# A change to a kernel

A Trainium2 kernel in Tile for eight cores. Each change is traced through the code before it is run; then its result is given, and at the end why.

## The inputs

From the reference program:

~~~python
D_MODEL = 2048
BATCH = 1
SEQ = 256
DEPTH = 1
CHUNK = 64
NORM_EPS = 1e-6
RWKV_HEAD_DIM = 64
RWKV_HEADS = D_MODEL // RWKV_HEAD_DIM
RWKV_DECAY_LORA = 96
RWKV_AAA_LORA = 96
RWKV_GATE_LORA = 256
RWKV_GN_EPS = 64e-5
GDN_HEAD_DIM = 128
GDN_HEADS = D_MODEL // GDN_HEAD_DIM
GDN_CONV = 4
D_FF = -(-8 * D_MODEL // (3 * 256)) * 256
RWKV_SPLITS = (D_MODEL, D_MODEL, D_MODEL, RWKV_DECAY_LORA, RWKV_AAA_LORA, RWKV_GATE_LORA)
RWKV_COLS = sum(RWKV_SPLITS)
IN_SPLITS = (RWKV_COLS, 3 * D_MODEL, D_MODEL, GDN_HEADS, GDN_HEADS, D_MODEL, D_MODEL)
IN_COLS = sum(IN_SPLITS)
kernel_name = 'hybrid_rwkv7_gdn_sandwich_block'
_drawn_inputs = setup_float32
def setup_float32(seed: int = 0) -> dict:
    key = jax.random.key(0)
    ks = jax.random.split(key, 26)
    L, D = DEPTH, D_MODEL
    nrm = lambda kk, shape, s: s * jax.random.normal(kk, shape, jnp.float32)
    gain = lambda kk, shape: 1.0 + nrm(kk, shape, 0.05)
    dt = jnp.exp(jax.random.uniform(ks[21], (L, GDN_HEADS), jnp.float32, math.log(1e-3), math.log(1e-1)))
    return {
        'x': nrm(ks[0], (BATCH, SEQ, D), 1.0),
        'norm_mix_pre': gain(ks[1], (L, D)),
        'norm_mix_post': gain(ks[2], (L, D)),
        'norm_ffn_pre': gain(ks[3], (L, D)),
        'norm_ffn_post': gain(ks[4], (L, D)),
        'w_in': nrm(ks[5], (L, D, IN_COLS), D ** -0.5),
        'rwkv_mix': jax.random.uniform(ks[6], (L, RWKV_COLS), jnp.float32),
        'rwkv_w0': jnp.linspace(-5.0, 1.0, D, dtype=jnp.float32)[None, :] + nrm(ks[7], (L, D), 0.1),
        'rwkv_w2': nrm(ks[8], (L, RWKV_DECAY_LORA, D), 0.1 * RWKV_DECAY_LORA ** -0.5),
        'rwkv_a0': nrm(ks[9], (L, D), 0.1),
        'rwkv_a2': nrm(ks[10], (L, RWKV_AAA_LORA, D), 0.1 * RWKV_AAA_LORA ** -0.5),
        'rwkv_g2': nrm(ks[11], (L, RWKV_GATE_LORA, D), RWKV_GATE_LORA ** -0.5),
        'rwkv_k_k': 0.85 + nrm(ks[12], (L, D), 0.05),
        'rwkv_k_a': gain(ks[13], (L, D)),
        'rwkv_r_k': nrm(ks[14], (L, RWKV_HEADS, RWKV_HEAD_DIM), 0.1),
        'rwkv_ln_w': gain(ks[15], (L, D)),
        'rwkv_ln_b': nrm(ks[16], (L, D), 0.02),
        'gdn_conv_w': nrm(ks[17], (L, GDN_CONV, 3 * D), GDN_CONV ** -0.5),
        'gdn_a_log': jnp.log(jax.random.uniform(ks[18], (L, GDN_HEADS), jnp.float32, 1.0, 16.0)),
        'gdn_dt_bias': dt + jnp.log(-jnp.expm1(-dt)),
        'gdn_norm_w': gain(ks[19], (L, GDN_HEAD_DIM)),
        'w_out': nrm(ks[20], (L, D, D), D ** -0.5),
        'ffn_w_gate': nrm(ks[22], (L, D, D_FF), D ** -0.5),
        'ffn_w_up': nrm(ks[23], (L, D, D_FF), D ** -0.5),
        'ffn_w_down': nrm(ks[24], (L, D_FF, D), D_FF ** -0.5),
    }
def setup_float32(seed=0):
    import zlib
    import numpy as np
    out = dict(_drawn_inputs(seed))
    spreads = {}
    factors = {'rwkv_w2': 8.0, 'rwkv_k_k': 4.411, 'rwkv_ln_b': 5.102}
    for name, (base, spread) in spreads.items():
        noise = np.random.default_rng([zlib.crc32(name.encode()), seed]).standard_normal(out[name].shape)
        drawn = base * np.exp(spread * noise) if base else spread * noise
        out[name] = jnp.asarray(drawn.astype(out[name].dtype))
    for name, factor in factors.items():
        out[name] = (out[name] * factor).astype(out[name].dtype)
    return out
def setup_inputs():
    return {k: jnp.asarray(v).astype(jnp.bfloat16) for k, v in setup_float32(0).items()}
~~~

## The kernel

This version passes the check below. Parts that the changes do not touch are left out, as marked.

~~~python
import numpy as np
import ml_dtypes
import concourse.bass as bass
from concourse import mybir
from concourse.kernels.custom_comms import mesh
BF = mybir.dt.bfloat16
F32 = mybir.dt.float32
U16 = mybir.dt.uint16
A = mybir.ActivationFunctionType
M = mybir.AluOpType
AXL = mybir.AxisListType
G8 = [list(range(8))]
AX = ("core_a", "core_b", "hbm")
D = 2048
KC = 16
CDEC = -0.5 * float(np.exp(-0.5))
def input_shard_spec():
    s = {}
    for n in ["rwkv_w0", "rwkv_a0", "rwkv_k_k", "rwkv_k_a", "rwkv_ln_w", "rwkv_ln_b",
              "gdn_a_log", "gdn_dt_bias", "norm_mix_post", "norm_ffn_post"]:
        s[n] = (None, AX)
    s["rwkv_r_k"] = (None, AX, None)
    for n in ["rwkv_w2", "rwkv_a2", "rwkv_g2", "w_out", "ffn_w_gate", "ffn_w_up", "ffn_w_down"]:
        s[n] = (None, None, AX)
    return s
# ... lines 26 to 45 left out
def kernel(tc, ins, outs):
    nc = tc.nc
    V, S, P, T = nc.vector, nc.scalar, nc.gpsimd, nc.tensor
    SP = nc.sync
# ... lines 50 to 53 left out
    with ExitStack() as es:
        cp = es.enter_context(tc.sbuf_pool(name="const", bufs=1))
        wp = es.enter_context(tc.sbuf_pool(name="wts", bufs=1))
        kp = es.enter_context(tc.sbuf_pool(name="keep", bufs=1))
# ... lines 58 to 61 left out
        def proj_ps():
            return pj.tile([128, 512], F32, name="proj", tag="proj")
        def sc_ps(t=None):
            if t is None:
                t = "AB"[sc_ps.n % 2]
                sc_ps.n += 1
            return ps.tile([128, 512], F32, name="sc" + t, tag="sc" + t)
        sc_ps.n = 0
        def tr_ps():
            return pt.tile([128, 1024], BF, name="tr", tag="tr")
        def sm_ps():
            return pm.tile([128, 512], F32, name="sm", tag="sm")
        es_rec = ExitStack()
        cur = [es_rec.enter_context(tc.sbuf_pool(name="rec", bufs=1))]
        def sb(shape, dt, name, tag=None, bufs=None):
            return cur[0].tile(shape, dt, name=name, tag=tag or name, bufs=bufs)
        def fl(ap):
            n = len(ap.shape)
            if n == 3:
                return ap.rearrange("p a b -> p (a b)")
            if n == 4:
                return ap.rearrange("p a b c -> p (a b c)")
            return ap
        def run(*gens):
            gens = list(gens)
            while gens:
                for g in list(gens):
                    try:
                        next(g)
                    except StopIteration:
                        gens.remove(g)
        st_ = {}
        BG = []
        def pump(n=1):
            for _ in range(n):
                for g in list(BG):
                    if next(g, StopIteration) is StopIteration:
                        BG.remove(g)
        def chain(*gens):
            for g in gens:
                yield from g
# ... lines 103 to 105 left out
        mk = cp.tile([128, len(names), 128], BF, name="mk")
        idt = cp.tile([128, 128], BF, name="idt")
        ident = idt[:]
        x_tm = sb([128, 2, 2048], BF, "x_tm", tag="xm")
        rowsA = cp.tile([16, 128], BF, name="rowsA")
        neghalf = cp.tile([128, 16], F32, name="neghalf")
        epst = cp.tile([128, 1], F32, name="epst")
        ones1 = cp.tile([128, 1], BF, name="ones1")
        mf = cp.tile([128, 2, 128], F32, name="mf")
        rowsB = cp.tile([10, 128], BF, name="rowsB")
        rowm = cp.tile([1, 448], BF, name="rowm")
        mix3 = cp.tile([3, 256], BF, name="mix3")
        vec = cp.tile([128, 20], F32, name="vec")
        MK = {n: mk[:, i, :] for i, n in enumerate(names)}
        identf, trif = mf[:, 0, :], mf[:, 1, :]
        wlo = wp.tile([128, KC, 60], BF, name="wlo")
        xn = sb([128, KC, 256], BF, "xn")
        xss = sb([128, 2], F32, "xss")
        vecA = cp.tile([128, 16], F32, name="vecA")
        rowsC = cp.tile([21, 128], BF, name="rowsC")
        agb = cp.tile([128, 2, 2], BF, name="agb")
        cvr = cp.tile([4, 3, 256], BF, name="cvr")
# ... lines 128 to 130 left out
        rst = cp.tile([128, 4, 128], BF, name="rst")
        pq = sb([128, 3, 2, 259], BF, "pq")
        w13 = kp.tile([128, 3, 256], BF, name="w13")
        xt0 = kp.tile([128, 2048], BF, name="xt0")
        xo = kp.tile([128, 2, 256], BF, name="xo")
        RZ = [sb([128, 5, 4, 128], BF, "RZ%d" % g) for g in range(2)]
        def wtile(name):
            wtile.n += 1
            return wp.tile([128, KC, 256], BF, name=name, tag="w%d" % ((wtile.n - 1) % 7))
        wtile.n = 0
        def wload(name, c0, w=None):
            if w is None:
                w = wtile(name)
            SP.dma_start(out=w[:], in_=w_in[:, :, bass.ds(pid_s * 256 + c0, 256)])
            return w
        def rsq(src, n, scale, eps, name, dt=F32):
            t = sb([128, n], F32, name + "_t")
            V.tensor_scalar(t[:], src, scale, eps, M.mult, M.add)
            r = sb([128, n], dt, name + "_r")
            P.tensor_tensor(r[:], t[:], neghalf[:, 0:n], M.pow)
            return r
        def rsqA(src, n, scale, eps, name):
            t = sb([128, n], F32, name + "_t")
            S.activation(t[:], src, A.Sqrt, scale=scale, bias=eps)
            r = sb([128, n], F32, name + "_r")
            V.reciprocal(r[:], t[:])
            return r
# ... lines 158 to 160 left out
        with tc.manual_schedule():
# ... lines 162 to 167 left out
            actw = cp.tile([128, 1], F32, name="actw")
# ... lines 169 to 208 left out
            tps = [tr_ps(), pj.tile([128, 1024], BF, name="xtp", tag="proj"), pj.tile([128, 1024], BF, name="xtp", tag="proj"),
                   ps.tile([128, 1024], BF, name="xtp", tag="scA")]
# ... lines 211 to 242 left out
            MM = sb([128, 2, 4, 2, 2, 128], BF, "MM", tag="xm")
            MKT = MM[:, 0]
            MBT = MM[:, 1]
# ... lines 246 to 254 left out
        def proj_g(res, w, c0=0, m0=128, m1=128, c1=128, step=8):
            pp = proj_ps()
            res.append(pp)
            n = 0
            for m, (c, w_) in enumerate(((c0, m0), (c1, m1))):
                for k in range(KC):
                    T.matmul(pp[0:w_, m * 256:(m + 1) * 256], w[:, k, c:c + w_], xn[:, k, :], start=k == 0, stop=k == KC - 1)
                    n += 1
                    if n % step == 0:
                        yield
        def proj(w, c0=0, m0=128, m1=128, c1=128):
            res = []
            for _ in proj_g(res, w, c0, m0, m1, c1):
                pump()
            return res[0]
        def shiftmix(out, src, np_, mc, oc):
            S.activation(out[0:np_, :], src[0:np_, :], A.Identity, scale=oc[0:np_])
            V.scalar_tensor_tensor(out[0:np_, 1:256], src[0:np_, 0:255], mc[0:np_], out[0:np_, 1:256], M.mult, M.add)
        def shiftmix2(dst, src, i0, di):
            for j in range(2):
                S.activation(dst[:, j, :], src[:, j * 256:(j + 1) * 256], A.Identity, scale=omm[:, i0 + di * j:i0 + di * j + 1])
            for j in range(2):
                V.scalar_tensor_tensor(dst[:, j, 1:256], src[:, j * 256:j * 256 + 255], vec[:, i0 + di * j:i0 + di * j + 1], dst[:, j, 1:256], M.mult, M.add)
        def col(i, src=None):
            return (src or vec)[:, i:i + 1]
        es_lo.close()
        hwall = [kp.tile([128, 8, 256], BF, name="hwall%d" % c) for c in range(2)]
        mall = [kp.tile([128, 8, 256], BF, name="mall%d" % c) for c in range(2)]
        ssa = [kp.tile([128, 8, 1], F32, name="ssa%d" % c) for c in range(2)]
        ss2a = [kp.tile([128, 8, 1], F32, name="ss2a%d" % c) for c in range(2)]
# ... lines 285 to 287 left out
        def ag(dst, src, cc=cc, sems=sems_a):
            s_ = sems.pop(0)
            cc.remote_dma_broadcast_einops(dst, src, remote_sem=s_, repeat="R p f -> S p R f")
            cc.wait_inc(s_, 16, acquire=[dst])
        wk = wload("wk", 2048, wk_)
        w2a2 = wp.tile([96, 2, 256], BF, name="w2a2")
        SP.dma_start(out=w2a2[:, 0, :], in_=ins["rwkv_w2"][0])
        SP.dma_start(out=w2a2[:, 1, :], in_=ins["rwkv_a2"][0])
        wr = wload("wr", 0)
        wv = wload("wv", 4096)
        g2 = wp.tile([128, 2, 256], BF, name="g2")
        SP.dma_start(out=g2[:], in_=ins["rwkv_g2"][0].rearrange("(k p) c -> p k c", p=128))
# ... lines 300 to 326 left out
        cvw = cp.tile([128, 24], F32, name="cvw")
        V.tensor_copy(cvw[:], trc[:, 0:24])
        dg = kp.tile([128, 24, 128], BF, name="dg", tag="dgx")
        def gproj(g, w):
            res = []
            yield from proj_g(res, w)
            S.activation(pq[:, g, :, 3:259], res[0][:].rearrange("p (h t) -> p h t", h=2), A.Identity)
            for i in range(g * 8, g * 8 + 8):
                V.tensor_scalar(dg[:, i, :], ident, cvw[:, i:i + 1], None, M.mult)
        def conv(g, nm):
            cps = sc_ps()
            for h in range(2):
                for tap in range(4):
                    T.matmul(cps[:, h * 256:(h + 1) * 256], dg[:, (g * 2 + h) * 4 + tap, :], pq[:, g, h, tap:tap + 256], start=tap == 0, stop=tap == 3)
            t_ = sb([128, 512], BF, "tsil", bufs=2)
            S.activation(t_[:], cps[:], A.Tanh, scale=0.5)
            s2 = sb([128, 2, 256], BF, "s2" + nm)
            V.scalar_tensor_tensor(fl(s2[:]), t_[:], 1.0, cps[:], M.add, M.mult)
            return s2
# ... lines 346 to 360 left out
        omm = cp.tile([128, 20], F32, name="omm")
        V.tensor_scalar(omm[:], vec[:], -1.0, 1.0, M.mult, M.add)
        hv = cp.tile([128, 4], F32, name="hv")
        V.tensor_scalar(hv[:], vec[:, 0:4], 0.5, None, M.mult)
        nvec = cp.tile([128, 10], F32, name="nvec")
        V.tensor_scalar(nvec[:], vec[:, 0:10], -1.0, None, M.mult)
        blkrk = cp.tile([128, 2, 128], BF, name="blkrk")
# ... lines 368 to 422 left out
        QK = sb([128, 4, 128], BF, "QK")
        Xb = sb([128, 4, 128], BF, "Xb")
        Kd = sb([128, 2, 128], BF, "Kd")
        def gdn_scores():
# ... lines 427 to 441 left out
            GB = sc_ps()
# ... lines 443 to 478 left out
            NT = sb([128, 4, 128], BF, "NT")
# ... lines 480 to 489 left out
        def gdn_tok():
# ... lines 491 to 504 left out
            for h in range(2):
                T.transpose(tgv[:, (4 + h) * 128:(5 + h) * 128], kh[:, h, 0:128], ident)
            for q in range(4):
                S.activation(Xb[:, q, :], tgv[:, q * 128:(q + 1) * 128], A.Identity, scale=beh[:, q // 2, q % 2:q % 2 + 1])
# ... lines 509 to 511 left out
        def levels(g):
            tg = "A" if g == 0 else "B"
            gs = slice(g * 4, g * 4 + 4)
            Tc, Yc = T0[:, gs, :], Y0[:, gs, :]
            for li, b in enumerate((2, 4, 8, 16, 32)):
                def half(ap, w):
                    return ap.rearrange("p (n w b) -> p n w b", w=2, b=b)[:, :, w, :]
                def half4(ap, w):
                    return ap.rearrange("p q (n w b) -> p q n w b", w=2, b=b)[:, :, :, w, :]
                def ps4(t):
                    return t[:, 0:256].rearrange("p (q n b) -> p q n b", q=4, b=b)
                R = RZ[g % 2][:, li]
                p1 = sc_ps(tg)
                for q in range(4):
                    T.matmul(p1[:, q * 64:(q + 1) * 64], Nn[:, g * 4 + q, :], half(Yc[:, q, :], 1), start=True, stop=True)
                V.copy_predicated(half4(R, 1), half(MK["u%d" % b], 1).unsqueeze(1).to_broadcast([128, 4, 64 // b, b]).bitcast(U16), ps4(p1))
                yield
                p3 = sc_ps(tg)
                for q in range(4):
                    T.matmul(p3[:, q * 64:(q + 1) * 64], Tc[:, q, :], half(R[:, q, :], 1), start=True, stop=True)
                p2 = sc_ps(tg)
                for q in range(4):
                    T.matmul(p2[:, q * 64:(q + 1) * 64], R[:, q, :], half(Tc[:, q, :], 0), start=True, stop=True)
                S.activation(half4(Yc, 1), ps4(p3), A.Identity)
                if g < 2:
                    S.activation(half4(Tc, 0), ps4(p2), A.Identity)
                else:
                    V.tensor_copy(half4(Tc, 0), ps4(p2))
                if g == 2:
                    P.tensor_copy(R, ident.unsqueeze(1).to_broadcast([128, 4, 128]))
                yield
            p1 = sc_ps(tg)
            for q in range(4):
                T.matmul(p1[0:64, q * 64:(q + 1) * 64], Nn[64:128, g * 4 + q, 0:64], Yc[64:128, q, 64:128], start=True, stop=True)
            R6 = sb([64, 4, 64], BF, "R6%d" % g)
            S.activation(fl(R6[:]), p1[0:64, 0:256], A.Identity)
            yield
            p3 = sc_ps(tg)
            for q in range(4):
                T.matmul(p3[0:64, q * 64:(q + 1) * 64], Tc[0:64, q, 0:64], R6[:, q, :], start=True, stop=True)
            V.tensor_copy(Yc[0:64, :, 64:128], p3[0:64, 0:256].rearrange("p (q t) -> p q t", q=4))
            yield
        run(gdn_scores())
        BG += [levels(2), gdn_tok()]
        pk = proj(wk)
# ... lines 557 to 565 left out
        for j in range(2):
            S.activation(sqk[:, j, :], k_[:, j, :], A.Square, scale=col(KK + j))
        sm1 = sm_ps()
        for tt in range(2):
            for j in range(2):
# ... lines 571 to 577 left out
        vecC = cp.tile([128, 21], F32, name="vecC")
        S.activation(vecC[:], trc[:, 0:21], A.Identity)
        LNW, LNB, GNW = 0, 2, 20
        wff = vecC[:, 4:20]
        rnb = sc_ps()
        for tt in range(2):
            for j in range(2):
                o = (tt * 2 + j) * 2
                T.matmul(rnb[:, (j * 2 + tt) * 128:(j * 2 + tt + 1) * 128], fl(rne[:, o:o + 2, :]), ident,
                         start=True, stop=True)
        kkh = sb([128, 4, 128], BF, "kkh")
        V.tensor_tensor(fl(kkh[:]), fl(kk_[:]), rnb[:], M.mult)
        RA = sb([128, 2, 2, 2, 128], BF, "RA")
# ... lines 591 to 607 left out
        def mask_bc(i, n):
            return mk[:, i, :].unsqueeze(1).to_broadcast([128, n, 128]).bitcast(U16)
        iLE, iGT, iL1, iU1 = (names.index(n_) for n_ in ("le", "gt", "l1", "u1"))
        def hsel(t, c, h2):
            return t[:, c * 4:c * 4 + 4, :].rearrange("p (j h) t -> p h j t", h=2)[:, h2]
        def scores(c, tg):
            for h2 in range(2):
                hp = slice(h2 * 64, h2 * 64 + 64)
                pn = sc_ps(tg)
                for j in range(2):
                    T.matmul(pn[:, j * 128:(j + 1) * 128], RA[hp, j, c, 1, :], Bt_[hp, j, c, :], start=True, stop=True)
                pb = sc_ps(tg)
                for j in range(2):
                    T.matmul(pb[:, j * 256:(j + 1) * 256], Bt_[hp, j, c, :], RA[hp, j, c, :, :].rearrange("p w t -> p (w t)"), start=True, stop=True)
                yield
                pn4 = pn[:, 0:256].rearrange("p (j t) -> p j t", j=2)
                V.copy_predicated(hsel(Nn, c, h2), mask_bc(iGT, 2), pn4)
                V.copy_predicated(hsel(T0, c, h2), mask_bc(iL1, 2), pn4)
                pb4 = pb[:].rearrange("p (j w t) -> p j w t", j=2, w=2)
                V.copy_predicated(hsel(Y0, c, h2), mask_bc(iU1, 2), pb4[:, :, 1, :])
                V.copy_predicated(MBT[:, :, c, 0, :].rearrange("p (j h) t -> p h j t", h=2)[:, h2], mask_bc(iLE, 2), pb4[:, :, 0, :])
        def scores_k(c, tg):
            for h2 in range(2):
                hp = slice(h2 * 64, h2 * 64 + 64)
                pkk = sc_ps(tg)
                for j in range(2):
                    T.matmul(pkk[:, j * 256:(j + 1) * 256], Kt_[hp, j, c, :], RA[hp, j, c, :, :].rearrange("p w t -> p (w t)"), start=True, stop=True)
                yield
                for j in range(2):
                    V.copy_predicated(MKT[:, j * 2 + h2, c, :, :].rearrange("p w t -> p (w t)"), mk[:, iLE:iLE + 2, :].rearrange("p w t -> p (w t)").bitcast(U16),
                                      pkk[:, j * 256:(j + 1) * 256])
        def vside():
# ... lines 640 to 645 left out
            for c in range(2):
                for j in range(2):
                    T.transpose(tv[:, (c * 2 + j) * 128:(c * 2 + j + 1) * 128], v_[:, j, c * 128:(c + 1) * 128], ident)
            Vt = st_["Vt"] = sb([128, 2, 256], BF, "Vt")
            S.activation(fl(Vt[:]), tv[:, 0:512], A.Identity)
            yield
            tk = tr_ps()
            for i, t_ in enumerate((Kt_, Bt_)):
                for j in range(2):
                    T.transpose(tk[:, (i * 2 + j) * 128:(i * 2 + j + 1) * 128], t_[:, j, 0, :], ident)
            KBt = st_["KBt"] = sb([128, 2, 256], BF, "KBt")
            S.activation(fl(KBt[:]), tk[:, 0:512], A.Identity)
# ... lines 658 to 674 left out
        def gate_g(w, nm, dst, c):
            pp = proj_ps()
            for m in range(2):
                for k in range(KC):
                    T.matmul(pp[:, m * 128:(m + 1) * 128], w[:, k, m * 128:(m + 1) * 128], xn[:, k, c * 128:(c + 1) * 128], start=k == 0, stop=k == KC - 1)
                    if k % 8 == 7 and (m, k) != (1, KC - 1):
                        yield
            t_ = sb([128, 2, 128], BF, "tg" + nm, tag="tsil", bufs=2)
            S.activation(fl(t_[:]), pp[:, 0:256], A.Tanh, scale=0.5)
            cs = slice(c * 128, (c + 1) * 128)
            src = pp[:, 0:256].rearrange("p (j t) -> p j t", j=2) if nm == "z" else dst[:, :, cs]
            V.scalar_tensor_tensor(dst[:, :, cs], t_[:], 1.0, src, M.add, M.mult)
            yield
        def gate(w, nm, dst, c):
            run(gate_g(w, nm, dst, c))
        def rw_x(c):
            xp = sc_ps("A")
            for j in range(2):
                if c == 1:
                    T.matmul(xp[:, j * 128:(j + 1) * 128], RA[:, j, 1, 1, :], S0p[:, j, :], start=True, stop=False, skip_group_check=True)
                for h2 in range(2):
                    h = j * 2 + h2
                    T.matmul(xp[:, h * 64:(h + 1) * 64], MKT[:, h, c, 1, :], Vt[:, c, h * 64:(h + 1) * 64], start=c == 0, stop=True, skip_group_check=True)
            Xs = st_["Xs%d" % c] = sb([128, 256], BF, "Xs", bufs=2)
            S.activation(Xs[:], xp[:, 0:256], A.Identity)
            yield
        def rw_out(c):
            Xs = st_["Xs%d" % c]
            tg = "AB"[c]
            up = sc_ps(tg)
            yp = sc_ps(tg)
            for j in range(2):
                if c == 1:
                    T.matmul(yp[:, j * 128:(j + 1) * 128], RA[:, j, 1, 0, :], S0p[:, j, :], start=j == 0, stop=False, skip_group_check=True)
                for h2 in range(2):
                    h = j * 2 + h2
                    hs = slice(h * 64, (h + 1) * 64)
                    T.matmul(yp[:, hs], MKT[:, h, c, 0, :], Vt[:, c, hs], start=c == 0 and h == 0, stop=False, skip_group_check=True)
            for h in range(4):
                T.matmul(up[:, h * 64:(h + 1) * 64], Y0[:, c * 4 + h, :], Xs[:, h * 64:(h + 1) * 64], start=True, stop=True)
            U_ = sb([128, 256], BF, "U_", bufs=2)
            S.activation(U_[:], up[:, 0:256], A.Identity)
            yield
            for h in range(4):
                hs = slice(h * 64, (h + 1) * 64)
                T.matmul(yp[:, hs], MBT[:, h, c, 0, :], U_[:, hs], start=False, stop=True, skip_group_check=True)
            bs = sb([128, 4, 6], F32, "bs", bufs=2)
            st = sb([128, 4, 2], F32, "st", bufs=2)
            for h in range(4):
                V.bn_stats(bs[:, h, :], yp[:, h * 64:(h + 1) * 64])
            for h in range(4):
                V.bn_aggr(st[:, h, :], bs[:, h, :])
            rs = rsq(st[:, :, 1], 4, 1.0, 64e-5, "gn%d" % c)
            yc = sb([128, 4, 64], F32, "yc")
            V.tensor_tensor(yc[:], yp[:, 0:256].rearrange("p (h t) -> p h t", h=4), st[:, :, 0:1].to_broadcast([128, 4, 64]), M.subtract)
            if c == 0:
                sps = sc_ps(tg)
                for j in range(2):
                    js = slice(j * 128, (j + 1) * 128)
                    T.matmul(sps[:, js], KBt[:, 0, js], Vt[:, 0, js], start=True, stop=False)
                    T.matmul(sps[:, js], KBt[:, 1, js], U_[:, js], start=False, stop=True)
                for j in range(2):
                    V.scalar_tensor_tensor(S0p[:, j, :], sps[:, j * 128:(j + 1) * 128], scl[:, j:j + 1], MK["blk"], M.mult, M.mult)
            yield
            yn = sb([128, 4, 64], BF, "yn", bufs=2)
            V.tensor_tensor(yn[:], yc[:], rs[:].unsqueeze(2).to_broadcast([128, 4, 64]), M.mult)
            ty = tr_ps()
            for j in range(2):
                T.transpose(ty[:, j * 128:(j + 1) * 128], fl(yn[:])[:, j * 128:(j + 1) * 128], ident)
            cs = slice(c * 128, (c + 1) * 128)
            if c == 0:
                warm = sm_ps()
                for _ in range(9):
                    T.matmul(warm[:, 0:256], ident, fl(yn[:]), start=True, stop=True)
            V.tensor_tensor(ya[:, :, cs], ty[:, 0:256].rearrange("p (j t) -> p j t", j=2), og[:, :, cs], M.mult)
            V.tensor_tensor(mx[:, c], ya[:, :, cs], yb[:, :, cs], M.add)
            yield
        Sg = sb([128, 2, 128], BF, "Sg")
        mx = kp.tile([128, 2, 2, 128], BF, name="mx")
        hgn = cp.tile([128, 1], F32, name="hgn")
        V.tensor_scalar(hgn[:], vecC[:, GNW:GNW + 1], 0.5, None, M.mult)
        yb = sb([128, 2, 256], BF, "yb")
        def gd_out(c):
            if c == 0:
                Xc = Xb[:, 0:2, :]
            else:
                wps = sc_ps("BA"[c])
                for h in range(2):
                    T.matmul(wps[:, h * 128:(h + 1) * 128], kh[:, h, 128:256], Sg[:, h, :], start=True, stop=True)
                for h in range(2):
                    T.matmul(wps[:, 256 + h * 128:256 + (h + 1) * 128], qh[:, h, 128:256], Sg[:, h, :], start=True, stop=True)
                X1 = sb([128, 2, 128], BF, "X1")
                for h in range(2):
                    V.scalar_tensor_tensor(X1[:, h, :], wps[:, h * 128:(h + 1) * 128], nbeg[:, h:h + 1], Xb[:, 2 + h, :], M.mult, M.add)
                o1b = sb([128, 2, 128], F32, "o1b")
                for h in range(2):
                    S.activation(o1b[:, h, :], wps[:, 256 + h * 128:256 + (h + 1) * 128], A.Identity, scale=egc[:, 2 + h:3 + h])
                Xc = X1[:]
                yield
            up = sc_ps("BA"[c])
            for h in range(2):
                T.matmul(up[:, h * 128:(h + 1) * 128], Y0[:, 8 + c * 2 + h, :], Xc[:, h, :], start=True, stop=True)
            Ug = sb([128, 2, 128], BF, "Ug", bufs=2)
            V.tensor_copy(fl(Ug[:]), up[:, 0:256])
            yield
            if c == 0:
                sgp = sc_ps("BA"[c])
                for h in range(2):
                    T.matmul(sgp[:, h * 128:(h + 1) * 128], Kd[:, h, :], Ug[:, h, :], start=True, stop=True)
                S.activation(fl(Sg[:]), sgp[:, 0:256], A.Identity)
            op = sc_ps("BA"[c])
            for h in range(2):
                T.matmul(op[:, h * 128:(h + 1) * 128], QK[:, c * 2 + h, :], Ug[:, h, :], start=True, stop=True)
            O = sb([128, 2, 128], F32, "O", bufs=2)
            if c == 0:
                V.tensor_copy(fl(O[:]), op[:, 0:256])
            else:
                V.tensor_tensor(fl(O[:]), op[:, 0:256], fl(o1b[:]), M.add)
            oss = sb([128, 2], F32, "oss", bufs=2)
            jk = sb([128, 128], BF, "jk")
            for h in range(2):
                S.activation(jk[:], O[:, h, :], A.Square, accum_out=oss[:, h:h + 1])
            yield
            ro = rsq(oss[:], 2, 1.0 / 128, 1e-6, "ro%d" % c)
            On = sb([128, 2, 128], BF, "On", bufs=2)
            for h in range(2):
                V.tensor_scalar(On[:, h, :], O[:, h, :], ro[:, h:h + 1], None, M.mult)
            to = tr_ps()
            for h in range(2):
                T.transpose(to[:, h * 128:(h + 1) * 128], On[:, h, :], ident)
            cs = slice(c * 128, (c + 1) * 128)
            S.activation(yb[:, :, cs], to[:, 0:256].rearrange("p (h t) -> p h t", h=2), A.Identity, scale=hgn[:])
            yield
        wo = wp.tile([128, KC, 256], BF, name="wo", tag="w2")
        SP.dma_start(out=wo[:], in_=ins["w_out"][0].rearrange("(k p) c -> p k c", p=128))
        SP.dma_start(out=xt0[:], in_=ins["x"][0, 0:128, :])
        fg, fu = (ins[n_][0].rearrange("(k p) c -> p k c", p=128) for n_ in ("ffn_w_gate", "ffn_w_up"))
        def wslot(nm, i):
            return wp.tile([128, KC, 256], BF, name=nm, tag="w%d" % i)
        G0, U0, G1_ = wslot("G0", 3), wslot("U0", 4), wslot("G1", 5)
        SP.dma_start(out=G0[:], in_=fg[:, :, 0:256])
        SP.dma_start(out=U0[:], in_=fu[:, :, 0:256])
        SP.dma_start(out=G1_[:], in_=fg[:, :, 256:512])
        wlast = []
        def wsel(i, m, k):
            U1, W4, W5 = wlast
            if i < 4:
                return ((G0, U0), (G1_, U1))[i // 2][m][:, k, i % 2 * 128:i % 2 * 128 + 128]
            return (W4 if i == 4 else W5)[:, k, m * 128:(m + 1) * 128]
        fd = ins["ffn_w_down"][0].rearrange("(r q) c -> r q c", r=8)
        def fold(c):
            cs = slice(c * 128, (c + 1) * 128)
            bvc = bv[:].rearrange("p (j t) -> p j t", j=2)[:, :, cs]
            V.tensor_tensor(bvc, bvc, og[:, :, cs], M.mult)
            for j in range(2):
                S.activation(og[:, j, cs], og[:, j, cs], A.Identity, scale=col(LNW + j, vecC))
            V.tensor_tensor(yb[:, :, cs], yb[:, :, cs], z2[:, :, cs], M.mult)
            V.tensor_tensor(yb[:, :, cs], yb[:, :, cs], bvc, M.add)
        ywb = kp.tile([128, 256], BF, name="ywb")
        htm = kp.tile([128, 2, 256], F32, name="htm")
        jk2 = kp.tile([128, 256], BF, name="jk2")
        def wout(c):
            yop = proj_ps()
            for k in range(KC):
                T.matmul(yop[:, 0:256], mall[c][:, k // 2, (k % 2) * 128:(k % 2 + 1) * 128], wo[:, k, :], start=k == 0, stop=k == KC - 1)
                if k % 4 == 3 and k < KC - 1:
                    yield
            ssl = kp.tile([128, 1], F32, name="ssl%d" % c)
            S.activation(jk2[:], yop[:, 0:256], A.Square, accum_out=ssl[:])
            ag(ssa[c][:], ssl[:])
            if c == 0:
                V.tensor_tensor(ywb[:], yop[:, 0:256], w13[:, 0, :], M.mult)
                ag(hwall[0][:], ywb[:])
            V.tensor_tensor(htm[:, c, :], yop[:, 0:256], w13[:, 0, :], M.mult)
            yield
        def send_mx(c):
            ag(mall[c][:], fl(mx[:, c]))
        run(scores(0, "A"), *BG)
        BG.clear()
        run(levels(0))
        run(vside(), scores_k(0, "B"))
        Vt, KBt, bv, og = (st_[n] for n in ("Vt", "KBt", "bv", "og"))
        run(rw_x(0))
        gate(wz, "z", z2, 0)
        run(gd_out(0))
        gate(wga, "a", og, 0)
        gate(wgb, "b", z2, 0)
        fold(0)
        run(rw_out(0))
        gate(wz, "z", z2, 1)
        hx0 = kp.tile([128, KC, 128], BF, name="hx0", tag="dgx")
        dra = kp.tile([128, 128], BF, name="dra")
        def total(src, nm, eps):
            t_ = sb([128, 1], F32, nm)
            V.tensor_reduce(t_[:], src[:].rearrange("p r t -> p t r"), AXL.X, M.add)
            if eps is None:
                return rsqA(t_[:], 1, 1.0 / D, epst[:, 0:1], nm + "r")
            return rsq(t_[:], 1, 1.0 / D, eps, nm + "r")
        def bcast(r):
            bp = sm_ps()
            T.matmul(bp[:, 0:128], r[:, 0:1].to_broadcast([128, 128]), identf, start=True, stop=True)
            return bp
        ra = [None, None]
        def h_mm(b):
            hp = sc_ps("A")
            for kk in range(4):
                k = b * 4 + kk
                T.matmul(hp[:, kk * 128:(kk + 1) * 128], xt0[:, k * 128:(k + 1) * 128], ident, start=True, stop=False)
                T.matmul(hp[:, kk * 128:(kk + 1) * 128], hwall[0][:, k // 2, (k % 2) * 128:(k % 2 + 1) * 128], dra[:], start=False, stop=True)
            V.tensor_tensor(hx0[:, b * 4:b * 4 + 4, :], hp[:].rearrange("p (k t) -> p k t", k=4),
                            wff[:, b * 4:b * 4 + 4].unsqueeze(2).to_broadcast([128, 4, 128]), M.mult)
        def resid(c):
            V.scalar_tensor_tensor(htm[:, c, :], htm[:, c, :], ra[c][:, 0:1], xo[:, c, :], M.mult, M.add)
            s2 = sb([128, 1], F32, "s2_%d" % c)
            S.activation(jk2[:], htm[:, c, :], A.Square, accum_out=s2[:, 0:1])
            ag(ss2a[c][:], s2[:])
        def hsend1():
            V.tensor_tensor(hwt[:], htm[:, 1, :], w13[:, 2, :], M.mult)
            th_ = tr_ps()
            for j in range(2):
                T.transpose(th_[:, j * 128:(j + 1) * 128], hwt[:, j * 128:(j + 1) * 128], ident)
            V.tensor_copy(fl(hw1[:]), th_[:, 0:256])
            ag(hwall[1][:], fl(hw1[:]))
        def ffn_h0():
            fp = st_["fp1"] = proj_ps()
            h_mm(0)
            for b in range(4):
                if b < 3:
                    h_mm(b + 1)
                if b == 1:
                    resid(0)
                for k in range(b * 4, b * 4 + 4):
                    for ii in range(2):
                        for m in range(2):
                            T.matmul(fp[:, (ii * 2 + m) * 128:(ii * 2 + m + 1) * 128], (G0, U0)[m][:, k, ii * 128:(ii + 1) * 128], hx0[:, k, :],
                                     start=k == 0 and ii == 0 and m == 0, stop=k == KC - 1, skip_group_check=True)
                yield
        E_ = mybir.EngineType
        with tc.manual_schedule(engines={E_.PE, E_.DVE, E_.Activation, E_.Pool}):
            send_mx(0)
            wlast.append(wslot("U1", 6))
            P.memset(wlast[0][0:1, 0, 0:1], 0.0)
            side = chain(scores(1, "B"), levels(1), rw_out(1))
            side2 = chain(gd_out(1), scores_k(1, "A"), rw_x(1))
            def both(g, *sides, n=None):
                while n is None or n > 0:
                    if next(g, side) is side:
                        return
                    for s_ in sides:
                        next(s_, None)
                    n = n and n - 1
            next(side)
            both(gate_g(wga, "a", og, 1), side)
            both(wout(0), side, side2)
            gb = gate_g(wgb, "b", z2, 1)
            both(gb, side, side2, n=3)
            ra[0] = total(ssa[0], "ra0", 4e-6)
            V.tensor_scalar(dra[:], ident, ra[0][:, 0:1], None, M.mult)
            both(gb, side2)
            for n_, sl in (("W4", 0), ("W5", 1)):
                t_ = wslot(n_, sl)
                wlast.append(t_)
                P.memset(t_[0:1, 0, 0:256:64], 0.0)
            fh = ffn_h0()
            both(fh, side, side2, n=1)
            fold(1)
            both(fh, side, side2)
            run(side2)
            run(side)
            send_mx(1)
        SP.dma_start(out=wlast[0][:], in_=fu[:, :, 256:512])
        SP.dma_start(out=wlast[1][:, :, 0:128], in_=fg[:, :, 512:640])
        SP.dma_start(out=wlast[1][:, :, 128:256], in_=fu[:, :, 512:640])
        SP.dma_start(out=wlast[2][:, :, 0:64], in_=fg[:, :, 640:704])
        SP.dma_start(out=wlast[2][:, :, 64:128], in_=fu[:, :, 640:704])
        fp1 = st_["fp1"]
        es_rec.close()
        cur[0] = es.enter_context(tc.sbuf_pool(name="post", bufs=1, reuse_waits="tile"))
        ss3a = [sb([128, 8, 1], F32, "ss3a%d" % c) for c in range(2)]
        hpc = [sb([128, 8, 4, 128], BF, "hpc%d" % c) for c in range(2)]
        hpd = [sb([128, 8, 2, 128], BF, "hpd%d" % c) for c in range(2)]
        oall = [sb([128, 8, 256], BF, "oall%d" % c) for c in range(2)]
        hw1 = sb([128, 2, 128], BF, "hw1")
        hwt = sb([128, 256], BF, "hwt")
        hid = [sb([128, 6, 128], BF, "hid%d" % c) for c in range(2)]
        rbb = [sb([128, 128], F32, "rbb%d" % c) for c in range(2)]
        wdA = sb([128, 8, 4, 256], BF, "wdA")
        wdB = sb([128, 8, 2, 256], BF, "wdB")
        def norm2(c):
            r2 = total(ss2a[c], "rb%d" % c, 1e-6)
            bp = bcast(r2)
            V.tensor_copy(rbb[c][:], bp[:, 0:128])
        def ffn_mm(c, i0, i1, fp=None, o=0):
            fp = fp or proj_ps()
            for ii, i in enumerate(range(i0, i1), o):
                for m in range(2 if i < 5 else 1):
                    for k in range(KC):
                        T.matmul(fp[:, (ii * 2 + m) * 128:(ii * 2 + m + 1) * 128], wsel(i, m, k),
                                 hx0[:, k, :] if c == 0 else hwall[1][:, k // 2, (k % 2) * 128:(k % 2 + 1) * 128],
                                 start=k == 0, stop=k == KC - 1)
            return fp
        def ffn_act(c, i0, i1, fp):
            gu = sb([128, 2, 2, 128], BF, "gu", bufs=2)
            gth = sb([128, 2, 128], BF, "gth", bufs=2)
            nf = min(i1, 5) - i0
            V.tensor_tensor(gu[:, 0:nf], fp[:, 0:nf * 256].rearrange("p (i m t) -> p i m t", m=2, t=128),
                            rbb[c][:].unsqueeze(1).unsqueeze(1).to_broadcast([128, nf, 2, 128]), M.mult)
            if i1 == 6:
                o = nf * 256
                V.tensor_tensor(gu[0:64, 1, 0, :], fp[0:64, o:o + 128], rbb[c][0:64, :], M.mult)
                V.tensor_tensor(gu[0:64, 1, 1, :], fp[64:128, o:o + 128], rbb[c][64:128, :], M.mult)
            def act(pp_, a, b):
                S.activation(gth[0:pp_, a:b], gu[0:pp_, a:b, 0, :], A.Tanh, scale=0.5)
                V.scalar_tensor_tensor(gth[0:pp_, a:b], gth[0:pp_, a:b], 1.0, gu[0:pp_, a:b, 0, :], M.add, M.mult)
                V.tensor_tensor(hid[c][0:pp_, i0 + a:i0 + b, :], gth[0:pp_, a:b], gu[0:pp_, a:b, 1, :], M.mult)
            act(128, 0, nf)
            if i1 == 6:
                act(64, 1, 2)
        def down_mm(c):
            dp = sc_ps()
            seq = [(r, i) for i in range(5) for r in range(8)] + [(r, 5) for r in range(8)]
            for n_, (r, i) in enumerate(seq):
                np_ = 128 if i < 5 else 64
                hh, wd_, ii = (hpc[c], wdA, i) if i < 4 else (hpd[c], wdB, i - 4)
                T.matmul(dp[:, 0:256], hh[0:np_, r, ii, :], wd_[0:np_, r, ii, :], start=n_ == 0, stop=n_ == len(seq) - 1)
            return dp
        def down_ss(c, dp):
            s3 = sb([128, 1], F32, "s3_%d" % c)
            S.activation(jk2[:], dp[:, 0:256], A.Square, accum_out=s3[:, 0:1])
            ag(ss3a[c][:], s3[:], cc2, sems_b)
        def fin(c, dp):
            r3 = total(ss3a[c], "r3%d" % c, None)
            ot = sb([128, 256], F32, "ot%d" % c)
            oo = sb([128, 256], BF, "oo%d" % c)
            V.scalar_tensor_tensor(ot[:], dp[:, 0:256], r3[:, 0:1], w13[:, 1, :], M.mult, M.mult)
            V.tensor_tensor(oo[:], ot[:], htm[:, c, :], M.add)
            ag(oall[c][:], oo[:], cc2, sems_b)
            SP.dma_start(out=outs[0][0, c * 128:(c + 1) * 128, :].rearrange("p (r c) -> p r c", r=8), in_=oall[c][:])
        def hsend(c, part):
            if part == 0:
                ag(hpc[c][:].rearrange("p r i t -> p r (i t)"), fl(hid[c][:, 0:4, :]), cc2, sems_b)
            else:
                ag(hpd[c][:].rearrange("p r i t -> p r (i t)"), fl(hid[c][:, 4:6, :]), cc2, sems_b)
        with tc.manual_schedule(engines={E_.PE, E_.DVE, E_.Activation, E_.Pool}):
            for c in range(2):
                V.memset(hid[c][64:128, 5, :], 0.0)
            norm2(0)
            fp2 = proj_ps()
            ffn_mm(0, 2, 3, fp2)
            ffn_act(0, 0, 2, fp1)
            run(wout(1))
            ffn_mm(0, 3, 4, fp2, 1)
            ra[1] = total(ssa[1], "ra1", 4e-6)
            resid(1)
            fp3 = proj_ps()
            ffn_mm(0, 4, 5, fp3)
            hsend1()
            P.memset(wdA[0:1, :, 0, 0:1], 0.0)
            P.memset(wdB[0:1, 0, :, 0:1], 0.0)
            ffn_act(0, 2, 4, fp2)
            es_cc.close()
            sh = [t[:] for l in (ss3a, hpc, hpd, oall) for t in l]
            with tc.collective(replica_groups=G8, shared_outs=sh, sems=8) as cc2:
                sems_b = list(cc2.sems)
                for r in range(8):
                    SP.dma_start(out=wdA[:, r, :, :], in_=fd[r, 0:512, :].rearrange("(i p) c -> p i c", p=128))
                SP.dma_start(out=wdB[:, :, 0, :], in_=fd[:, 512:640, :].rearrange("r p c -> p r c"))
                SP.dma_start(out=wdB[0:64, :, 1, :], in_=fd[:, 640:704, :].rearrange("r p c -> p r c"))
                ffn_mm(0, 5, 6, fp3, 1)
                hsend(0, 0)
                fp1 = ffn_mm(1, 0, 2)
                ffn_act(0, 4, 6, fp3)
                hsend(0, 1)
                norm2(1)
                fp2 = ffn_mm(1, 2, 4)
                ffn_act(1, 0, 2, fp1)
                fp3 = ffn_mm(1, 4, 6)
                ffn_act(1, 2, 4, fp2)
                hsend(1, 0)
                d0 = down_mm(0)
                ffn_act(1, 4, 6, fp3)
                hsend(1, 1)
                down_ss(0, d0)
# ... lines 1058 to 1062 left out
~~~

## The check

Each version is built for the chip and then run in the instruction-level simulator with its race detector on. The run must end, and the outputs must be finite and agree with the reference within bounds. A version can fail by a data race, a semaphore race, a deadlock, NaN or inf, wrong values, a read of memory that it has not written, or a refusal by the build. The simulator fills memory that was never written with NaN and refuses most reads of bytes that still belong to an earlier tile. Tile gives a tile its slot at its first write; tiles of one tag take their slots in the order in which the code first writes them, while other ready work may be reordered; a deadlock over slots is found when the kernel is built.

## Change 1, to the kernel above

~~~diff
--- before.py
+++ after.py
@@ -738,14 +738,11 @@
             yield
             yn = sb([128, 4, 64], BF, "yn", bufs=2)
             V.tensor_tensor(yn[:], yc[:], rs[:].unsqueeze(2).to_broadcast([128, 4, 64]), M.mult)
+            yield
             ty = tr_ps()
             for j in range(2):
                 T.transpose(ty[:, j * 128:(j + 1) * 128], fl(yn[:])[:, j * 128:(j + 1) * 128], ident)
             cs = slice(c * 128, (c + 1) * 128)
-            if c == 0:
-                warm = sm_ps()
-                for _ in range(9):
-                    T.matmul(warm[:, 0:256], ident, fl(yn[:]), start=True, stop=True)
             V.tensor_tensor(ya[:, :, cs], ty[:, 0:256].rearrange("p (j t) -> p j t", j=2), og[:, :, cs], M.mult)
             V.tensor_tensor(mx[:, c], ya[:, :, cs], yb[:, :, cs], M.add)
             yield
@@ -796,9 +793,11 @@
                 S.activation(jk[:], O[:, h, :], A.Square, accum_out=oss[:, h:h + 1])
             yield
             ro = rsq(oss[:], 2, 1.0 / 128, 1e-6, "ro%d" % c)
+            yield
             On = sb([128, 2, 128], BF, "On", bufs=2)
             for h in range(2):
                 V.tensor_scalar(On[:, h, :], O[:, h, :], ro[:, h:h + 1], None, M.mult)
+            yield
             to = tr_ps()
             for h in range(2):
                 T.transpose(to[:, h * 128:(h + 1) * 128], On[:, h, :], ident)
@@ -830,6 +829,7 @@
                 S.activation(og[:, j, cs], og[:, j, cs], A.Identity, scale=col(LNW + j, vecC))
             V.tensor_tensor(yb[:, :, cs], yb[:, :, cs], z2[:, :, cs], M.mult)
             V.tensor_tensor(yb[:, :, cs], yb[:, :, cs], bvc, M.add)
+            yield
         ywb = kp.tile([128, 256], BF, name="ywb")
         htm = kp.tile([128, 2, 256], F32, name="htm")
         jk2 = kp.tile([128, 256], BF, name="jk2")
@@ -859,7 +859,7 @@
         run(gd_out(0))
         gate(wga, "a", og, 0)
         gate(wgb, "b", z2, 0)
-        fold(0)
+        run(fold(0))
         run(rw_out(0))
         gate(wz, "z", z2, 1)
         hx0 = kp.tile([128, KC, 128], BF, name="hx0", tag="dgx")
@@ -908,14 +908,29 @@
                         for m in range(2):
                             T.matmul(fp[:, (ii * 2 + m) * 128:(ii * 2 + m + 1) * 128], (G0, U0)[m][:, k, ii * 128:(ii + 1) * 128], hx0[:, k, :],
                                      start=k == 0 and ii == 0 and m == 0, stop=k == KC - 1, skip_group_check=True)
-                yield
+                    if k % 2 == 1:
+                        yield
+        rbb = [kp.tile([128, 128], F32, name="rbb%d" % c) for c in range(2)]
+        def norm2(c):
+            r2 = total(ss2a[c], "rb%d" % c, 1e-6)
+            bp = bcast(r2)
+            V.tensor_copy(rbb[c][:], bp[:, 0:128])
+        def ffn_mm(c, i0, i1, fp, o=0):
+            for ii, i in enumerate(range(i0, i1), o):
+                for m in range(2 if i < 5 else 1):
+                    for k in range(KC):
+                        T.matmul(fp[:, (ii * 2 + m) * 128:(ii * 2 + m + 1) * 128], wsel(i, m, k),
+                                 hx0[:, k, :] if c == 0 else hwall[1][:, k // 2, (k % 2) * 128:(k % 2 + 1) * 128],
+                                 start=k == 0, stop=k == KC - 1)
+                        if k % 8 == 7:
+                            yield
         E_ = mybir.EngineType
         with tc.manual_schedule(engines={E_.PE, E_.DVE, E_.Activation, E_.Pool}):
             send_mx(0)
             wlast.append(wslot("U1", 6))
             P.memset(wlast[0][0:1, 0, 0:1], 0.0)
             side = chain(scores(1, "B"), levels(1), rw_out(1))
-            side2 = chain(gd_out(1), scores_k(1, "A"), rw_x(1))
+            side2 = chain(gd_out(1), scores_k(1, "A"), rw_x(1), fold(1))
             def both(g, *sides, n=None):
                 while n is None or n > 0:
                     if next(g, side) is side:
@@ -925,7 +940,10 @@
                     n = n and n - 1
             next(side)
             both(gate_g(wga, "a", og, 1), side)
-            both(wout(0), side, side2)
+            w0_ = wout(0)
+            both(w0_, n=2)
+            next(side)
+            both(w0_)
             gb = gate_g(wgb, "b", z2, 1)
             both(gb, side, side2, n=3)
             ra[0] = total(ssa[0], "ra0", 4e-6)
@@ -935,10 +953,12 @@
                 t_ = wslot(n_, sl)
                 wlast.append(t_)
                 P.memset(t_[0:1, 0, 0:256:64], 0.0)
-            fh = ffn_h0()
-            both(fh, side, side2, n=1)
-            fold(1)
-            both(fh, side, side2)
+            both(ffn_h0(), side, side2)
+            fp2 = proj_ps()
+            t2 = ffn_mm(0, 2, 3, fp2)
+            both(t2, side, side2, n=2)
+            norm2(0)
+            both(t2, side, side2)
             run(side2)
             run(side)
             send_mx(1)
@@ -957,22 +977,8 @@
         hw1 = sb([128, 2, 128], BF, "hw1")
         hwt = sb([128, 256], BF, "hwt")
         hid = [sb([128, 6, 128], BF, "hid%d" % c) for c in range(2)]
-        rbb = [sb([128, 128], F32, "rbb%d" % c) for c in range(2)]
         wdA = sb([128, 8, 4, 256], BF, "wdA")
         wdB = sb([128, 8, 2, 256], BF, "wdB")
-        def norm2(c):
-            r2 = total(ss2a[c], "rb%d" % c, 1e-6)
-            bp = bcast(r2)
-            V.tensor_copy(rbb[c][:], bp[:, 0:128])
-        def ffn_mm(c, i0, i1, fp=None, o=0):
-            fp = fp or proj_ps()
-            for ii, i in enumerate(range(i0, i1), o):
-                for m in range(2 if i < 5 else 1):
-                    for k in range(KC):
-                        T.matmul(fp[:, (ii * 2 + m) * 128:(ii * 2 + m + 1) * 128], wsel(i, m, k),
-                                 hx0[:, k, :] if c == 0 else hwall[1][:, k // 2, (k % 2) * 128:(k % 2 + 1) * 128],
-                                 start=k == 0, stop=k == KC - 1)
-            return fp
         def ffn_act(c, i0, i1, fp):
             gu = sb([128, 2, 2, 128], BF, "gu", bufs=2)
             gth = sb([128, 2, 128], BF, "gth", bufs=2)
@@ -1018,16 +1024,13 @@
         with tc.manual_schedule(engines={E_.PE, E_.DVE, E_.Activation, E_.Pool}):
             for c in range(2):
                 V.memset(hid[c][64:128, 5, :], 0.0)
-            norm2(0)
-            fp2 = proj_ps()
-            ffn_mm(0, 2, 3, fp2)
             ffn_act(0, 0, 2, fp1)
             run(wout(1))
-            ffn_mm(0, 3, 4, fp2, 1)
+            run(ffn_mm(0, 3, 4, fp2, 1))
             ra[1] = total(ssa[1], "ra1", 4e-6)
             resid(1)
             fp3 = proj_ps()
-            ffn_mm(0, 4, 5, fp3)
+            run(ffn_mm(0, 4, 5, fp3))
             hsend1()
             P.memset(wdA[0:1, :, 0, 0:1], 0.0)
             P.memset(wdB[0:1, 0, :, 0:1], 0.0)
@@ -1040,15 +1043,18 @@
                     SP.dma_start(out=wdA[:, r, :, :], in_=fd[r, 0:512, :].rearrange("(i p) c -> p i c", p=128))
                 SP.dma_start(out=wdB[:, :, 0, :], in_=fd[:, 512:640, :].rearrange("r p c -> p r c"))
                 SP.dma_start(out=wdB[0:64, :, 1, :], in_=fd[:, 640:704, :].rearrange("r p c -> p r c"))
-                ffn_mm(0, 5, 6, fp3, 1)
+                run(ffn_mm(0, 5, 6, fp3, 1))
                 hsend(0, 0)
-                fp1 = ffn_mm(1, 0, 2)
+                fp1 = proj_ps()
+                run(ffn_mm(1, 0, 2, fp1))
                 ffn_act(0, 4, 6, fp3)
                 hsend(0, 1)
                 norm2(1)
-                fp2 = ffn_mm(1, 2, 4)
+                fp2 = proj_ps()
+                run(ffn_mm(1, 2, 4, fp2))
                 ffn_act(1, 0, 2, fp1)
-                fp3 = ffn_mm(1, 4, 6)
+                fp3 = proj_ps()
+                run(ffn_mm(1, 4, 6, fp3))
                 ffn_act(1, 2, 4, fp2)
                 hsend(1, 0)
                 d0 = down_mm(0)
~~~

### Trace

1. The hunks, in order.
 - rw_out: a yield before `ty` (tag tr); the `warm` matmuls (tag sm) go.
 - gd_out: yields after `ro` and after `On`.
 - fold: becomes a generator with one yield; fold(0) goes through `run`.
 - ffn_h0: yields every two k instead of every four.
 - `rbb` moves from the post pool to kp; norm2 and ffn_mm move up. ffn_mm becomes a generator, takes `fp` as given and yields when k % 8 == 7.
 - fold(1) joins side2; wout(0) runs with one side step in the middle.
 - ffn_h0, `fp2`, ffn_mm(0, 2, 3) and norm2(0) now run in the first manual block, before `send_mx(1)`.
 - The second block loses those calls; its ffn_mm calls get `run` and explicit `proj_ps()`.

2. Step counts of the generators. side is scores(1) with 2 yields, levels(1) with 5×2+2 = 12, rw_out(1) with 4: 18 steps. Step 15 is rw_out's first part, step 16 the statistics, 17 `yn`, 18 `mx`. side2 is gd_out(1) with 6, scores_k 2, rw_x 1, fold 1: step 9 writes `Xs1`, step 10 is fold(1).

3. Is fold(1) placed between its inputs and its reader? `next(side)` gives side 1. gate_g(wga) yields 4 times, so side reaches 5. `both(w0_, n=2)` advances no side, `next(side)` gives 6, and `both(w0_)` finishes wout(0). `both(gb, side, side2, n=3)` gives side 9, side2 3. `both(gb, side2)` runs gb's fourth part, which writes z2, and gives side2 4; gb then ends. ffn_h0 now yields 16/2 = 8 times. In its round r, side is 9+r and side2 is 4+r. `Xs1` comes at r = 5, its reader (side 15) at r = 6, fold(1) at r = 6. At r = 8 side is 17. The step that reads the scaled `og` and `yb` into `mx` is side 18, during t2. So z2, `og` and `yb` are complete before fold, and fold precedes `mx`. The order holds.

4. Can the longer life of scA tiles deadlock? scores_k now holds `pkk` across a yield beside h_mm, which also uses tag A. h_mm(0) and (1) fall in ffn_h0's round 1, h_mm(2) in round 3, h_mm(3) in round 5. The first pkk is allocated in round 3 after h_mm(2), and copied out in round 4, where the second is allocated. In round 5 h_mm(3) needs one more slot while the second pkk lives. The pool's size is in left-out lines, but rw_out(0) keeps `yp` open while `up` is written, both on tag A, so A has at least two slots. The first pkk's reader, a `copy_predicated` in round 4, stands earlier in DVE order than h_mm(3)'s multiply. No cycle. Tag B is used only by side here.

5. proj tags: gate a's tile, wout's `yop` and gb's tile are each read out before the next lives on. Then fp1 (ffn_h0) and fp2 are open together, as they were when fp2 was created ahead of `ffn_act(0, 0, 2, fp1)`. `yop` of wout(1) comes after fp1's reading in that call. The order fp1, fp2, yop, fp3 is unchanged.

6. Exchanges: `sems.pop(0)` order is mall0, ssa0, hwall0, ss2a0, mall1 both before and after, since resid(0) stays in ffn_h0 at b == 1 (round 3) and send_mx(1) stays last. norm2(0) reads `ss2a[0]` after t2's second step. Every core has issued resid(0)'s send several rounds earlier, and that send needs nothing from norm2. No wait cycle is visible. Removing `warm` takes away only a discarded PSUM result.

7. rbb in kp adds 1 KiB per partition while rec is open; the total cannot be formed. norm2(0)'s small tiles come from rec and are read before `es_rec.close()`. rbb itself survives in kp and is read by ffn_act after that. The [128,128] copy is a plain PSUM read by DVE.

8. Operands of the moved ffn_mm(0, 2, 3). The moving operand `hx0[:, k, :]` is filled by h_mm(0..3), all issued by ffn_h0's round 5, so it is complete. The stationary operand is `wsel(i, m, k)` with i = 2. `U1, W4, W5 = wlast` unpacks: U1 was appended at the block's start, W4 and W5 before ffn_h0, so three entries exist. `((G0, U0), (G1_, U1))[i // 2][m][:, k, i % 2 * 128:i % 2 * 128 + 128]` gives index 1. For m = 0 that is `G1_[:, k, 0:128]`, loaded by `SP.dma_start(out=G1_[:], in_=fg[:, :, 256:512])`, earlier in the code. For m = 1 it is `U1[:, k, 0:128]`.

9. Who writes U1 before m = 1? U1 is `wslot("U1", 6)`, a new [128, 16, 256] tile on tag w6. Its only write in the block is `P.memset(wlast[0][0:1, 0, 0:1], 0.0)`: one element of partition 0. Its load is `SP.dma_start(out=wlast[0][:], in_=fu[:, :, 256:512])`, which still stands after the manual block, behind `send_mx(1)`. In the old code ffn_mm(0, 2, 3) ran in the second block, after that load. Now t2's four steps are (m 0, k 0–7), (m 0, k 8–15), (m 1, k 0–7), (m 1, k 8–15). The first two run under `n=2`, norm2(0) follows, and the third starts with `U1[:, 0, 0:128]`.

10. Could the dependency tracking make the matmul wait for the DMA all the same? The DMA is traced after the reads, so the edge between them is write-after-read: the DMA waits for the matmul, not the other way. SP being outside the manual engines can only let that DMA start when those readers are done. For `U1` the matmul depends on the memset alone, which takes the slot. It therefore reads 127 partitions of a slot in which this tile has written nothing, and on partition 0 everything but one element.

11. What do those bytes hold? The slot of tag w6 is taken over by the memset from an earlier weight tile of the `w%d` cycle if one used it; otherwise it was never written. In either case the simulator's rule on unwritten or earlier-tile bytes applies at the first m = 1 matmul, ahead of any output comparison. No semaphore or race is needed for it, and no schedule avoids it.

12. The other `ffn_mm` calls read what is there: ffn_mm(0, 3, 4), (0, 4, 5) and the later ones run after all five weight DMAs are traced, and each has `run` around it, so no generator is left unconsumed.

13. Weighing: side order, tags and exchanges close; the read of U1 ahead of its load is certain on every schedule. The forecast is a refused read of bytes that this tile never wrote, met at the third step of t2. NaN or wrong values would be only the later face of the same fault.

Verdict before the run: it reads memory that it has not written, or goes out of bounds (chance of passing: 3 in 100).

### Result

The version read memory that it had not written, or went out of bounds.

~~~text
concourse.bass_interp.WorkerFailure: Worker process crashed during simulation: 6 (exit code 1)
Worker 6 raised RuntimeError: Attempt to read data for sbuf tensor U1_1438 (id: 174) accessed memory that's potentially conflicting with
- wz_375 (line 139, id: 60)
~~~

## Trying a fix

Step 9 found this fault. The refused tensor, `U1_1438`, is the tile of `wslot("U1", 6)`; `wz_375` is the earlier weight tile whose bytes still filled its slot. Worker 6 is the core that reported. The repair must trace U1's load after its one-element memset and before `t2`.

~~~diff
--- before.py
+++ after.py
@@ -930,4 +930,5 @@
             wlast.append(wslot("U1", 6))
             P.memset(wlast[0][0:1, 0, 0:1], 0.0)
+            SP.dma_start(out=wlast[0][:], in_=fu[:, :, 256:512])
             side = chain(scores(1, "B"), levels(1), rw_out(1))
             side2 = chain(gd_out(1), scores_k(1, "A"), rw_x(1), fold(1))
@@ -963,5 +964,4 @@
             run(side)
             send_mx(1)
-        SP.dma_start(out=wlast[0][:], in_=fu[:, :, 256:512])
         SP.dma_start(out=wlast[1][:, :, 0:128], in_=fg[:, :, 512:640])
         SP.dma_start(out=wlast[1][:, :, 128:256], in_=fu[:, :, 512:640])
~~~

The load now precedes the matmuls with m = 1 in the code, so they wait for it, and it waits for the memset and the last use of `wz`, which lies before the block. W4 and W5 are first read in the second block, after their loads. The failed run had already passed the build, so space and slots fit. What remains is a hidden fault in the rearranged side steps or exchanges, which the recount does not show. Chance of passing: 87 in 100.

The patched version passed the check.

The run confirms that with U1's load traced before `t2` the check passes, and with it the rest of change 1 as patched, though not on a chip. The patch cures the fault: a write of the whole tile now precedes the reads. It takes back no rearrangement of the change and moves only this load. Any place after the memset and before `t2`, such as just ahead of `both(ffn_h0(), side, side2)`, would do by the code.

## Why change 1 failed

The deciding rule, that most reads of bytes still belonging to an earlier tile are refused, is the checker's, and the message shows it. Tile orders accesses as the code writes them, so a load written after the matmul cannot protect it. Before the change, the same matmuls stood in the second manual block, after the load; that order protected them. A chip would be harmed too (not run): by the order in the code, the up projection would multiply by stale `wz` weights.

The trace in hindsight. Step 9 decided it: the one-element memset against a load that stands behind `send_mx(1)`, with the read in the third part of t2. Step 10 closed the doubt whether tracking might reverse that order. Both hold. One remark in step 1 is false, without effect on the verdict: it counts `ffn_h0` among the calls that the second block loses, but `fh = ffn_h0()` stood in the first block before the change too; only `fp2`, `ffn_mm(0, 2, 3)` and `norm2(0)` moved there. The recounts agree: side 18 steps, side2 10, gate 4, `ffn_h0` 8, t2 4, `rbb` 1 KiB.

Step 11 left open whether w6 had an earlier owner; the message settles it. Step 4 could not see the pool's size and took its lower bound of two slots from `rw_out(0)`, and step 7 formed no space total. The patched version keeps both arrangements, and it passed. The trace named no second fault, and the run showed none.

To carry over. When matmuls are moved earlier, follow each operand tile they select to the line that loads it, and check that this line still comes before them in the code. A one-element memset that claims a slot is not the load.
